# Attention value products restructured to one hi/lo stacked pair of matmuls per head, with scheduling edges around the branch merge and the first output projection

A Trainium2 kernel in Tile, reviewed for correctness before it was run.

## The reference

~~~python
import math
import jax, jax.numpy as jnp
from jax import lax
import numpy as np
D_MODEL = 1024
BATCH = 1
SEQ = 256
DEPTH = 1
HEAD_DIM = 64
A_HEADS = 6
IDX_HEADS = 8
IDX_DIM = 64
A_TOPK_MAX = 256
A_Q_BLOCK = 128
B_SLOTS = 4
B_PATTERNS = ((128, 1), (512, 4), (2048, 16))
B_GROUPS = 3
B_PAD = 2048
B_Q_BLOCK = 64
C_HEADS = 6
C_BLOCK = 256
C_TOPK = 3
C_Q_CHUNK = 32
N_BUCKETS = 32
MAX_DISTANCE = 2048
N_BIAS_HEADS = A_HEADS + B_GROUPS * B_SLOTS + C_HEADS
D_FF = 4 * D_MODEL
PLE_DIM = 256
N_BRANCH = 3
ALPHA = (2 * DEPTH) ** 0.25
BETA = (8 * DEPTH) ** -0.25
LN_EPS = 1e-5
NEG = -1e30
IN_WIDTHS = (
    A_HEADS * HEAD_DIM, HEAD_DIM, HEAD_DIM,
    IDX_HEADS * IDX_DIM, IDX_DIM, IDX_HEADS,
    B_GROUPS * B_SLOTS * HEAD_DIM, B_SLOTS * HEAD_DIM, B_SLOTS * HEAD_DIM,
    C_HEADS * HEAD_DIM, C_HEADS * HEAD_DIM, C_HEADS * HEAD_DIM,
)
D_IN = sum(IN_WIDTHS)
SPLIT_POINTS = tuple(int(c) for c in np.cumsum(IN_WIDTHS)[:-1])
kernel_name = "hybrid_dsa_dilated_moba_deepnorm"
def layer_norm(x, g, b):
    xf = x.astype(jnp.float32)
    mu = jnp.mean(xf, axis=-1, keepdims=True)
    var = jnp.mean(jnp.square(xf - mu), axis=-1, keepdims=True)
    return ((xf - mu) * lax.rsqrt(var + LN_EPS) * g + b).astype(x.dtype)
def rel_bucket(dist):
    n = jnp.maximum(dist, 0)
    max_exact = N_BUCKETS // 2
    nf = jnp.maximum(n, 1).astype(jnp.float32)
    large = max_exact + (jnp.log(nf / max_exact) / math.log(MAX_DISTANCE / max_exact)
                         * (N_BUCKETS - max_exact)).astype(jnp.int32)
    large = jnp.minimum(large, N_BUCKETS - 1)
    return jnp.where(n < max_exact, n, large)
def masked_softmax(logits, mask):
    return jax.nn.softmax(jnp.where(mask, logits.astype(jnp.float32), NEG), axis=-1)
def dsa_mixer(q, k, v, iq, ik, iw, bias_tab):
    bsz, s_len = q.shape[0], q.shape[1]
    topk = min(A_TOPK_MAX, s_len // 4)
    scale = HEAD_DIM ** -0.5
    iscale = IDX_DIM ** -0.5
    kpos = jnp.arange(s_len)
    qloc = jnp.arange(A_Q_BLOCK)
    def block(t0):
        qb = lax.dynamic_slice_in_dim(q, t0, A_Q_BLOCK, axis=1)
        iqb = lax.dynamic_slice_in_dim(iq, t0, A_Q_BLOCK, axis=1)
        iwb = lax.dynamic_slice_in_dim(iw, t0, A_Q_BLOCK, axis=1)
        tpos = t0 + qloc
        sc = jnp.einsum('bqhd,bsd->bqhs', iqb, ik) * iscale
        index = jnp.einsum('bqh,bqhs->bqs', iwb, jax.nn.relu(sc)).astype(jnp.float32)
        causal = kpos[None, :] <= tpos[:, None]
        index = jnp.where(causal[None], index, -jnp.inf)
        _, sel = lax.top_k(index, topk)
        ksel = jax.vmap(lambda kb, ib: kb[ib])(k, sel)
        vsel = jax.vmap(lambda vb, ib: vb[ib])(v, sel)
        dist = tpos[None, :, None] - sel
        bias = jnp.moveaxis(bias_tab[rel_bucket(dist)], -1, 2)
        logits = jnp.einsum('bqhd,bqkd->bqhk', qb, ksel).astype(jnp.float32) * scale + bias
        probs = masked_softmax(logits, (dist >= 0)[:, :, None, :])
        return jnp.einsum('bqhk,bqkd->bqhd', probs.astype(v.dtype), vsel)
    starts = jnp.arange(s_len // A_Q_BLOCK) * A_Q_BLOCK
    out = lax.map(block, starts)
    return jnp.moveaxis(out, 0, 1).reshape(bsz, s_len, A_HEADS * HEAD_DIM)
def dilated_mixer(q, k, v, bias_tab):
    bsz, s_len = q.shape[0], q.shape[1]
    scale = HEAD_DIM ** -0.5
    kp = jnp.pad(k, ((0, 0), (B_PAD, 0), (0, 0), (0, 0)))
    vp = jnp.pad(v, ((0, 0), (B_PAD, 0), (0, 0), (0, 0)))
    qloc = jnp.arange(B_Q_BLOCK)
    def block(t0):
        qb = lax.dynamic_slice_in_dim(q, t0, B_Q_BLOCK, axis=1)
        tpos = t0 + qloc
        maxes, denoms, outs = [], [], []
        for g, (win, dil) in enumerate(B_PATTERNS):
            offs = jnp.arange(win // dil + 1) * dil
            kc = lax.dynamic_slice_in_dim(kp, t0 + B_PAD - win, B_Q_BLOCK + win, axis=1)
            vc = lax.dynamic_slice_in_dim(vp, t0 + B_PAD - win, B_Q_BLOCK + win, axis=1)
            lidx = qloc[:, None] + win - offs[None, :]
            kg = kc[:, lidx]
            vg = vc[:, lidx]
            bias = bias_tab[rel_bucket(offs), g * B_SLOTS:(g + 1) * B_SLOTS].T
            logits = jnp.einsum('bqhd,bqjhd->bqhj', qb[:, :, g], kg).astype(jnp.float32) * scale + bias
            valid = (tpos[:, None] - offs[None, :]) >= 0
            logits = jnp.where(valid[None, :, None, :], logits, NEG)
            m = jnp.max(logits, axis=-1, keepdims=True)
            e = jnp.exp(logits - m)
            den = jnp.sum(e, axis=-1, keepdims=True)
            outs.append(jnp.einsum('bqhj,bqjhd->bqhd', (e / den).astype(v.dtype), vg))
            maxes.append(m)
            denoms.append(den)
        m_all = jnp.stack(maxes)
        wts = jnp.stack(denoms) * jnp.exp(m_all - jnp.max(m_all, axis=0, keepdims=True))
        wts = wts / jnp.sum(wts, axis=0, keepdims=True)
        return jnp.sum(wts.astype(v.dtype) * jnp.stack(outs), axis=0)
    starts = jnp.arange(s_len // B_Q_BLOCK) * B_Q_BLOCK
    out = lax.map(block, starts)
    return jnp.moveaxis(out, 0, 1).reshape(bsz, s_len, B_SLOTS * HEAD_DIM)
def moba_mixer(q, k, v, bias_tab):
    bsz, s_len, n_h, dh = q.shape
    scale = dh ** -0.5
    nblk = -(-s_len // C_BLOCK)
    pad = nblk * C_BLOCK - s_len
    kp = jnp.pad(k, ((0, 0), (0, pad), (0, 0), (0, 0)))
    vp = jnp.pad(v, ((0, 0), (0, pad), (0, 0), (0, 0)))
    kb = kp.reshape(bsz, nblk, C_BLOCK, n_h, dh)
    k_mean = jnp.mean(kb, axis=2)
    kbh = jnp.moveaxis(kb, 3, 1)
    vbh = jnp.moveaxis(vp.reshape(bsz, nblk, C_BLOCK, n_h, dh), 3, 1)
    ntop = min(C_TOPK, nblk)
    bi = jnp.arange(bsz)[:, None, None, None]
    hi = jnp.arange(n_h)[None, None, :, None]
    tab_h = bias_tab.T
    kin = jnp.arange(C_BLOCK)
    qloc = jnp.arange(C_Q_CHUNK)
    def chunk(t0):
        qc = lax.dynamic_slice_in_dim(q, t0, C_Q_CHUNK, axis=1)
        tpos = t0 + qloc
        cur = t0 // C_BLOCK
        gate = jnp.einsum('bqhd,bnhd->bqhn', qc, k_mean).astype(jnp.float32)
        gate = jnp.where(jnp.arange(nblk) < cur, gate, -jnp.inf)
        _, sel = lax.top_k(gate, ntop)
        ksel = kbh[bi, hi, sel]
        vsel = vbh[bi, hi, sel]
        dist_sel = tpos[None, :, None, None, None] - (sel[..., None] * C_BLOCK + kin)
        bias_sel = tab_h[hi[..., None], rel_bucket(dist_sel)]
        l_sel = jnp.einsum('bqhd,bqhnkd->bqhnk', qc, ksel).astype(jnp.float32) * scale + bias_sel
        valid_sel = jnp.broadcast_to((sel < cur)[..., None], l_sel.shape)
        kown = lax.dynamic_slice_in_dim(kp, cur * C_BLOCK, C_BLOCK, axis=1)
        vown = lax.dynamic_slice_in_dim(vp, cur * C_BLOCK, C_BLOCK, axis=1)
        dist_own = tpos[:, None] - (cur * C_BLOCK + kin)[None, :]
        bias_own = jnp.moveaxis(bias_tab[rel_bucket(dist_own)], -1, 1)[None]
        l_own = jnp.einsum('bqhd,bkhd->bqhk', qc, kown).astype(jnp.float32) * scale + bias_own
        valid_own = jnp.broadcast_to((dist_own >= 0)[None, :, None, :], l_own.shape)
        n_sel = ntop * C_BLOCK
        logits = jnp.concatenate([l_sel.reshape(bsz, C_Q_CHUNK, n_h, n_sel), l_own], axis=-1)
        mask = jnp.concatenate([valid_sel.reshape(bsz, C_Q_CHUNK, n_h, n_sel), valid_own], axis=-1)
        probs = masked_softmax(logits, mask).astype(v.dtype)
        p_sel = probs[..., :n_sel].reshape(bsz, C_Q_CHUNK, n_h, ntop, C_BLOCK)
        p_own = probs[..., n_sel:]
        return (jnp.einsum('bqhnk,bqhnkd->bqhd', p_sel, vsel)
                + jnp.einsum('bqhk,bkhd->bqhd', p_own, vown))
    starts = jnp.arange(s_len // C_Q_CHUNK) * C_Q_CHUNK
    out = lax.map(chunk, starts)
    return jnp.moveaxis(out, 0, 1).reshape(bsz, s_len, n_h * dh)
def setup_inputs(seed: int = 0) -> dict:
    key = jax.random.key(seed)
    ks = jax.random.split(key, 20)
    def nrm(k, shape, fan_in, gain=1.0):
        return jax.random.normal(k, shape, jnp.float32) * (gain * fan_in ** -0.5)
    def small(k, shape, s=0.02):
        return jax.random.normal(k, shape, jnp.float32) * s
    a_w = A_HEADS * HEAD_DIM
    b_w = B_SLOTS * HEAD_DIM
    c_w = C_HEADS * HEAD_DIM
    return {
        "x": jax.random.normal(ks[0], (BATCH, SEQ, D_MODEL), jnp.float32),
        "p": jax.random.normal(ks[1], (DEPTH, BATCH, SEQ, PLE_DIM), jnp.float32),
        "w_in": nrm(ks[2], (DEPTH, D_MODEL, D_IN), D_MODEL),
        "w_gate": nrm(ks[3], (DEPTH, D_MODEL, N_BRANCH * D_MODEL), D_MODEL),
        "w_br_a": nrm(ks[4], (DEPTH, a_w, D_MODEL), a_w, BETA),
        "w_br_b": nrm(ks[5], (DEPTH, b_w, D_MODEL), b_w, BETA),
        "w_br_c": nrm(ks[6], (DEPTH, c_w, D_MODEL), c_w, BETA),
        "w_out": nrm(ks[7], (DEPTH, D_MODEL, D_MODEL), D_MODEL, BETA),
        "ln1_g": 1.0 + small(ks[8], (DEPTH, D_MODEL)),
        "ln1_b": small(ks[9], (DEPTH, D_MODEL)),
        "w_up": nrm(ks[10], (DEPTH, D_MODEL, D_FF), D_MODEL, BETA),
        "w_down": nrm(ks[11], (DEPTH, D_FF, D_MODEL), D_FF, BETA),
        "w_ple_gate": nrm(ks[12], (DEPTH, D_MODEL, D_MODEL), D_MODEL),
        "w_ple": nrm(ks[13], (DEPTH, PLE_DIM, D_MODEL), PLE_DIM, BETA),
        "ln2_g": 1.0 + small(ks[14], (DEPTH, D_MODEL)),
        "ln2_b": small(ks[15], (DEPTH, D_MODEL)),
        "rel_bias": small(ks[16], (N_BUCKETS, N_BIAS_HEADS), 0.1),
    }
def reference(x, p, w_in, w_gate, w_br_a, w_br_b, w_br_c, w_out, ln1_g, ln1_b,
              w_up, w_down, w_ple_gate, w_ple, ln2_g, ln2_b, rel_bias):
    bsz, s_len, _ = x.shape
    bias_a = rel_bias[:, :A_HEADS]
    bias_b = rel_bias[:, A_HEADS:A_HEADS + B_GROUPS * B_SLOTS]
    bias_c = rel_bias[:, A_HEADS + B_GROUPS * B_SLOTS:]
    for i in range(DEPTH):
        proj = x @ w_in[i]
        aq, ak, av, iq, ik, iw, bq, bk, bv, cq, ck, cv = jnp.split(proj, SPLIT_POINTS, axis=-1)
        o_a = dsa_mixer(aq.reshape(bsz, s_len, A_HEADS, HEAD_DIM), ak, av,
                        iq.reshape(bsz, s_len, IDX_HEADS, IDX_DIM), ik, iw, bias_a)
        o_b = dilated_mixer(bq.reshape(bsz, s_len, B_GROUPS, B_SLOTS, HEAD_DIM),
                            bk.reshape(bsz, s_len, B_SLOTS, HEAD_DIM),
                            bv.reshape(bsz, s_len, B_SLOTS, HEAD_DIM), bias_b)
        o_c = moba_mixer(cq.reshape(bsz, s_len, C_HEADS, HEAD_DIM),
                         ck.reshape(bsz, s_len, C_HEADS, HEAD_DIM),
                         cv.reshape(bsz, s_len, C_HEADS, HEAD_DIM), bias_c)
        gates = jax.nn.sigmoid(x @ w_gate[i]).reshape(bsz, s_len, N_BRANCH, D_MODEL)
        merged = (gates[:, :, 0] * (o_a @ w_br_a[i])
                  + gates[:, :, 1] * (o_b @ w_br_b[i])
                  + gates[:, :, 2] * (o_c @ w_br_c[i]))
        x = layer_norm(ALPHA * x + merged @ w_out[i], ln1_g[i], ln1_b[i])
        h = jnp.square(jax.nn.relu(x @ w_up[i])) @ w_down[i]
        ple = jax.nn.sigmoid(x @ w_ple_gate[i]) * (p[i] @ w_ple[i])
        x = layer_norm(ALPHA * x + h + ple, ln2_g[i], ln2_b[i])
    return x
_drawn_inputs = setup_inputs
def setup_inputs(seed=0):
    import zlib
    import numpy as np
    out = dict(_drawn_inputs(seed))
    spreads = {}
    factors = {'ln1_g': 23.368,
     'ln1_b': 22.182,
     'ln2_g': 23.767,
     'ln2_b': 23.732,
     'rel_bias': 8.0,
     'p': 3.133,
     'w_ple_gate': 4.668,
     'w_ple': 3.118}
    for name, (base, spread) in spreads.items():
        noise = np.random.default_rng([zlib.crc32(name.encode()), seed]).standard_normal(out[name].shape)
        drawn = base * np.exp(spread * noise) if base else spread * noise
        out[name] = __import__('jax').numpy.asarray(drawn.astype(out[name].dtype))
    for name, factor in factors.items():
        out[name] = (out[name] * factor).astype(out[name].dtype)
    return out
~~~

## The kernel before

This version passed the check below.

~~~python
import math
from contextlib import ExitStack
import numpy as np
import concourse.bass as bass
import concourse.tile as tile
from concourse import mybir
from concourse._compat import with_exitstack
from concourse.masks import make_identity
F32 = mybir.dt.float32
F32R = mybir.dt.float32r
ALU = mybir.AluOpType
AF = mybir.ActivationFunctionType
AX = mybir.AxisListType
PSUM = bass.MemoryType.PSUM
DRAM = bass.MemoryType.DRAM
D = 1024
S = 256
KT = D // 128
DH = 64
N_BUCKETS = 32
MAX_DISTANCE = 2048
N_BIAS = 24
TOPK = 64
ALPHA = 2.0 ** 0.25
EPS = 1e-5
NEG = -1e30
GONE = -3e38
N_U = 384
COPIES = 23
AQ, AK, AV, IQ, IK, IW, BQ, BK, BV, CQ, CK, CV = (
    0, 384, 448, 512, 1024, 1088, 1096, 1864, 2120, 2376, 2760, 3144)
AHEAD = 4
QUADS = 3
LAST = 6
FIRST = 4
DV = 640
TASKS = ("4 va 5 g 6 7 g 8 g g 9 g 10 11 g 12 g g vb g 13 14 g g 15 16 g g 17 18 g g "
         "19 g c g c 20 g c g c 21 g c g c g g g c c a a a a o o o o").split()
class Weights:
    def __init__(self, tc, raw, part):
        self.tc, self.nc = tc, tc.nc
        self.raw, self.part = raw, part
        self.units, self.done, self.parts, self.after = [], 0, {}, ()
    def add(self, src, n, hi=None, lo=None, stage=None, by="v", urgent=0):
        i = len(self.units)
        self.units.append((src, n, hi, lo, stage, by, urgent))
        return i
    def _split(self, i):
        nc = self.nc
        src, n, hi, lo, r, by, _ = self.units[i]
        if callable(src):
            r = src()
        else:
            if r is None:
                r = self.raw.tile([128, 1024], F32, name="raw", tag="raw")[:, :n]
            nc.sync.dma_start(r, src)
        if hi is None:
            hi = self.part.tile([128, 1024], F32R, name="whi", tag="whi")[:, :n]
            lo = self.part.tile([128, 1024], F32R, name="wlo", tag="wlo")[:, :n]
        nc.scalar.copy(hi, r)
        cut = ((nc.vector, slice(None)),) if by == "v" else (
            (nc.vector, slice(0, by * n // 1024)), (nc.gpsimd, slice(by * n // 1024, n)))
        for e, c in cut:
            e.tensor_tensor(lo[:, c], r[:, c], hi[:, c].bitcast(F32), op=ALU.subtract)
        self.parts[i] = (hi, lo)
    def get(self, i, ahead=AHEAD):
        while self.done <= min(i + ahead, len(self.units) - 1):
            with ExitStack() as held:
                held.enter_context(self.tc.high_priority(offset=self.units[self.done][-1]))
                for ins in self.after:
                    held.enter_context(self.tc.issue_after(ins))
                self._split(self.done)
            self.done += 1
        return self.parts.pop(i)
@with_exitstack
def hybrid_layer(ctx: ExitStack, tc: tile.TileContext, x0, xn, pT, wqk, wva, wvb, wg, wbc, wba,
                 wout, wup, wdq, wdn, wpg, wple, lnrow, rel, mask, out):
    nc = tc.nc
    pe, act, dve, pool = nc.tensor, nc.scalar, nc.vector, nc.gpsimd
    keep = ctx.enter_context(tc.tile_pool(name="keep", bufs=1))
    raw = ctx.enter_context(tc.tile_pool(name="raw", bufs=5))
    part = ctx.enter_context(tc.tile_pool(name="part", bufs=5))
    qpool = ctx.enter_context(tc.tile_pool(name="q", bufs=8))
    dram = ctx.enter_context(tc.tile_pool(name="dr", bufs=1, space=DRAM))
    mm = ctx.enter_context(tc.tile_pool(name="mm", bufs=3, space=PSUM))
    banks = ctx.enter_context(tc.tile_pool(name="banks", bufs=1, space=PSUM))
    W = Weights(tc, raw, part)
    def turns(ids):
        while True:
            for i in ids:
                yield banks.tile([128, 512], F32, name=f"b{i}", tag=f"b{i}")
    ps_s, ps_t, ps_v, ps_a = turns((0, 1, 2)), turns((3,)), turns((4,)), turns((0, 1, 3, 2, 4))
    ident = keep.tile([128, 128], F32, name="ident")
    make_identity(nc, ident)
    half = keep.tile([128, 1], F32, name="half")
    warm = keep.tile([128, 1], F32, name="warm")
    ph = keep.tile([128, 2, S], F32R, name="ph")
    pl = keep.tile([128, 2, S], F32R, name="pl")
    pool.memset(half, -0.5)
    with tc.high_priority(offset=1000):
        act.activation(warm, half, AF.Exp)
    t = banks.tile([128, 512], F32, name="b4", tag="b4")
    for _ in range(13):
        pe.transpose(t[:, 0:128], ident, ident)
    def prod(ps, a, b, first, last, order=((0, 0), (0, 1), (1, 0))):
        for i, (x, y) in enumerate(order):
            pe.matmul(ps, lhsT=a[x], rhs=b[y], start=first and i == 0, stop=last and i == 2)
    HIGH_LAST = (0, 0), (1, 0), (0, 1)
    def gemm(ps, units, xs, k=0):
        for u in units:
            hi, lo = W.get(u)
            for o in range(0, hi.shape[1], 128):
                prod(ps, (hi[:, o:o + 128], lo[:, o:o + 128]), xs[k], k == 0, k == len(xs) - 1,
                     HIGH_LAST)
                k += 1
    mid = ctx.enter_context(ExitStack())
    pm = mid.enter_context(tc.tile_pool(name="pm", bufs=1))
    one = ctx.enter_context(ExitStack())
    right = lambda n, b: one.enter_context(tc.tile_pool(name=n, bufs=b, side="right"))
    p1, k1, kp = (right(n, b) for n, b in (("p1", 1), ("k1", 2), ("kp", 3)))
    xh = p1.tile([128, KT, S], F32R, name="xh")
    xl = p1.tile([128, KT, S], F32R, name="xl")
    xs = [(xh[:, k], xl[:, k]) for k in range(KT)]
    n_u = [0]
    def add(*a):
        i = n_u[0]
        n_u[0] += 1
        return W.add(*a, by=DV if i < 58 else "v")
    G = pm.tile([128, 24, S], F32, name="G")
    pm.tile([128, 8], F32, name="apart")
    u_q = [[] for _ in range(FIRST)]
    u_g, u_bc, u_ba, u_out = [], [], [], []
    for t in TASKS:
        if t == "va":
            u_va = [add(wva[i], 656) for i in range(4)]
        elif t == "vb":
            u_vb = [add(wvb[i], 768) for i in range(4)]
        elif t in "gcao":
            u, w, n = {"g": (u_g, wg, 1024), "c": (u_bc, wbc, 640), "a": (u_ba, wba, 768),
                       "o": (u_out, wout, 1024)}[t]
            u.append([add(w[len(u)], n)])
        else:
            u_q.append([add(wqk[int(t) - FIRST], 1024)])
    def toeplitz(h0, step):
        t = tp.tile([128, 3, 256], F32, name="T", tag="T")
        for i in range(3):
            nc.sync.dma_start(t[:, i], bass.AP(
                tensor=tabd.tensor,
                offset=tabd.offset + (h0 + i * step) * COPIES * N_U + 127,
                ap=[[N_U - 16, 8], [N_U - 1, 16], [1, 256]]))
        return t
    pth = [p1.tile([128, 512], F32R, name=f"pth{i}") for i in range(2)]
    ptl = [p1.tile([128, 512], F32R, name=f"ptl{i}") for i in range(2)]
    for t in pth + ptl:
        pool.memset(t[:, 0:128].bitcast(F32), 0.0)
    idx = p1.tile([128, 384], F32, name="idx")
    am = p1.tile([128, 384], F32, name="am")
    pool.memset(idx, 0.0)
    pool.affine_select(idx[:, 0:128], idx[:, 0:128], pattern=[[-1, 128]], compare_op=ALU.is_ge,
                       fill=NEG, base=0, channel_multiplier=1)
    pool.affine_select(idx[:, 128:384], idx[:, 128:384], pattern=[[-1, 256]],
                       compare_op=ALU.is_ge, fill=NEG, base=128, channel_multiplier=1)
    QC = (slice(0, 128), slice(128, 384))
    def mmbank(shape):
        t = mm.tile([128, 512], F32, name="mm", tag="mm")
        return t[:, 0:256] if shape == 256 else t
    last, low, added = [None], [None], [None]
    def q_pair(ps, scale=-0.125):
        q = qpool.tile([128, 2, S], F32R, name="q", tag="q")
        last[0] = act.mul(q[:, 0], ps, scale).ins
        low[0] = dve.scalar_tensor_tensor(q[:, 1], ps, scale, q[:, 0].bitcast(F32),
                                          op0=ALU.mult, op1=ALU.subtract).ins
        return q
    def k_pair(a, b=None):
        k = (kp if b is None else k1).tile([128, 2, S], F32R, name="k", tag="k")
        for d, ps in ((slice(0, 128), a),) if b is None else ((slice(0, 64), a),
                                                             (slice(64, 128), b)):
            last[0] = act.copy(k[d, 0], ps).ins
            dve.tensor_tensor(k[d, 1], ps, k[d, 0].bitcast(F32), op=ALU.subtract)
        return k
    n_g, n_c = [0], [0]
    def fill(what):
        for w in what:
            if w == "g":
                ps = mmbank(256)
                gemm(ps, u_g[n_g[0]], xs)
                act.activation(G[:, n_g[0]], ps, AF.Tanh, scale=0.5)
                n_g[0] += 1
                continue
            f = n_c[0]
            n_c[0] += 1
            hi, lo = W.get(u_bc[f][0])
            ps = mmbank(512).rearrange("p (i s) -> p i s", i=2)
            for i, (k0, k1) in enumerate(((3, 5), (5, 8))):
                for k in range(k0, k1):
                    c = slice((k - 3) * 128, (k - 2) * 128)
                    prod(ps[:, i], (hi[:, c], lo[:, c]), (op[:, k, 0], op[:, k, 1]), k == k0,
                         k == k1 - 1)
            g = G[:, 3 * f + 1:3 * f + 3]
            dve.scalar_tensor_tensor(g, g, 1.0, ps, op0=ALU.add, op1=ALU.mult)
            dve.tensor_tensor(g[:, 0], g[:, 0], g[:, 1], op=ALU.add)
    def feat(f):
        ps = mmbank(256)
        gemm(ps, u_q[f], xs)
        if f > 4:
            next(side, None)
        return ps
    def logits(q, k):
        ss = [next(ps_s)[:, 0:384] for _ in range(2)]
        with tc.high_priority(offset=500):
            for b in range(2):
                c = slice(b * 128, (b + 1) * 128)
                for i, (x, y) in enumerate(((1, 0), (0, 0), (0, 1))):
                    for h in (1, 0):
                        d = slice(64 * h, 64 * h + 64)
                        m = pe.matmul(ss[h][:, QC[b]], lhsT=q[d, x, c],
                                      rhs=k[d, y, 0:128 * (b + 1)], start=i == 0, stop=i == 2)
                        if b or i or not h:
                            tc.keep_in_program_order(m)
        return ss
    V = p1.tile([128, 2, 11, 128], F32R, name="V")
    iw = p1.tile([128, 2, 8], F32, name="iw")
    op = pm.tile([128, 8, 2, S], F32R, name="op")
    def values(units, n, h0, heads, withiw):
        pss = [mmbank(512) for _ in range(2)]
        for i in range(4):
            hi, lo = W.get(units[i])
            for j in range(2):
                k = 2 * i + j
                c = slice(j * n, (j + 1) * n)
                for b in range(2):
                    t = slice(b * 128, (b + 1) * 128)
                    prod(pss[b][:, :n], (xh[:, k, t], xl[:, k, t]), (hi[:, c], lo[:, c]),
                         k == 0, k == KT - 1)
        v_out(pss, n, h0, heads, withiw)
    def v_out(pss, n, h0, heads, withiw):
        for b in range(2):
            src = pss[b][:, :heads * DH].rearrange("p (h d) -> p h d", d=DH)
            if withiw:
                act.copy(iw[:, b], pss[b][:, heads * DH:n])
            act.copy(V[:, b, h0:h0 + heads, 0:DH], src)
            dve.tensor_tensor(V[:, b, h0:h0 + heads, DH:128], src,
                              V[:, b, h0:h0 + heads, 0:DH].bitcast(F32), op=ALU.subtract)
    n_pt = [0]
    def attend(P, vh, o, h):
        hi, lo = pth[n_pt[0] % 2], ptl[n_pt[0] % 2]
        n_pt[0] += 1
        t = next(ps_t)
        pe.transpose(t[:, 0:128], P[:, 256:384], ident)
        pe.transpose(t[:, 128:256], P[:, 0:128], ident)
        pe.transpose(t[:, 256:384], P[:, 128:256], ident)
        act.copy(hi[:, 128:512], t[:, 0:384])
        dve.tensor_tensor(lo[:, 128:512], t[:, 0:384], hi[:, 128:512].bitcast(F32),
                          op=ALU.subtract)
        v = next(ps_v)
        pe.matmul(v[:, 0:S], lhsT=V[:, 0, vh], rhs=hi[:, 256:512], start=True, stop=False)
        pe.matmul(v[:, 0:S], lhsT=V[:, 0, vh], rhs=lo[:, 256:512], start=False, stop=False)
        pe.matmul(v[:, 0:S], lhsT=V[:, 1, vh], rhs=hi[:, 0:256], start=False, stop=False)
        pe.matmul(v[:, 0:S], lhsT=V[:, 1, vh], rhs=lo[:, 0:256], start=False, stop=True)
        x = wk2.tile([64, S], F32, name="ov", tag="ov")
        act.copy(x, v[64:128, 0:S])
        dve.tensor_tensor(o[64 * h:64 * h + 64], v[0:64, 0:S], x, op=ALU.add)
    def pair_out(o, kt):
        act.copy(op[:, kt, 0], o)
        dve.tensor_tensor(op[:, kt, 1], o, op[:, kt, 0].bitcast(F32), op=ALU.subtract)
    def scale_rows(P, den):
        r = sm.tile([128, 2], F32, name="r", tag="r")
        dve.reciprocal(r, den)
        for b in range(2):
            act.mul(P[:, QC[b]], P[:, QC[b]], r[:, b:b + 1])
    def head(s, t0, t1, vh, o, h):
        e = wk.tile([128, 384], F32, name="e", tag="e")
        mx = sm.tile([128, 2], F32, name="mx", tag="mx")
        den = sm.tile([128, 2], F32, name="den", tag="den")
        for b, t in enumerate((t0, t1)):
            dve.tensor_tensor_reduce(e[:, QC[b]], s[h][:, QC[b]], t, op0=ALU.add, op1=ALU.min,
                                     scale=1.0, scalar=-GONE, accum_out=mx[:, b:b + 1])
        for b in range(2):
            act.activation(e[:, QC[b]], e[:, QC[b]], AF.Exp, bias=mx[:, b:b + 1], scale=-1.0,
                           accum_out=den[:, b:b + 1])
        scale_rows(e, den)
        attend(e, vh, o, h)
    def slots(qs, k, Ts, vh, o):
        es = [wk2.tile([128, 3, 384], F32, name="eb", tag="eb") for _ in range(2)]
        mxs = [sm.tile([128, 2, 3], F32, name="mxb", tag="mxb") for _ in range(2)]
        for g in range(3):
            s = logits(qs[g], k)
            for h in range(2):
                for b, t in enumerate((Ts[h][:, g, 128:256], Ts[h][:, g, :])):
                    dve.tensor_tensor_reduce(es[h][:, g, QC[b]], s[h][:, QC[b]], t, op0=ALU.add,
                                             op1=ALU.min, scale=1.0, scalar=-GONE,
                                             accum_out=mxs[h][:, b, g:g + 1])
        for h in range(2):
            e = es[h]
            m = sm.tile([128, 2], F32, name="mx", tag="mx")
            den = sm.tile([128, 2], F32, name="den", tag="den")
            dve.tensor_reduce(m, mxs[h], axis=AX.X, op=ALU.min)
            for b in range(2):
                act.activation(e[:, :, QC[b]], e[:, :, QC[b]], AF.Exp, bias=m[:, b:b + 1],
                               scale=-1.0, accum_out=den[:, b:b + 1])
            pool.tensor_tensor(e[:, 0], e[:, 0], e[:, 1], op=ALU.add)
            added[0] = pool.tensor_tensor(e[:, 0], e[:, 0], e[:, 2], op=ALU.add).ins
            scale_rows(e[:, 0], den)
            attend(e[:, 0], vh + h, o, h)
    def bias_table():
        tab, gone = (pm.tile([N_BIAS, N_U], F32, name=n) for n in ("tab", "gone"))
        pool.dma_start(tab, rel)
        pool.dma_start(gone, mask)
        return tab, gone
    tab, gone = bias_table()
    with ExitStack() as begin:
        st = begin.enter_context(tc.tile_pool(name="st", bufs=1, side="right"))
        sh, sl = (st.tile([128, KT, FIRST * 128], F32R, name=n) for n in ("sh", "sl"))
        g0 = G.rearrange("p i s -> p (i s)").rearrange("p (k c) -> p k c", k=KT)
        cut = [((0, 384), (384, 768)) if k == 0 else ((0, 768),) for k in range(KT)]
        with tc.high_priority(offset=1000):
            for k in range(KT):
                for i, (a, b) in enumerate(cut[k]):
                    e = nc.scalar if i else nc.sync
                    e.dma_start(g0[:, k, a:b], x0[k, :, a:b])
            for k in range(KT):
                act.copy(xh[:, k], g0[:, k, 0:S])
                for a, b in cut[k]:
                    a = max(a, S)
                    act.copy(sh[:, k, a - S:b - S], g0[:, k, a:b])
                dve.tensor_tensor(xl[:, k], g0[:, k, 0:S], xh[:, k].bitcast(F32), op=ALU.subtract)
                dve.tensor_tensor(sl[:, k], g0[:, k, S:], sh[:, k].bitcast(F32), op=ALU.subtract)
        first = [next(ps_s if f < 3 else ps_t)[:, 0:S] for f in range(FIRST)]
        for k in range(KT):
            for i, (w, x) in enumerate(((sh, xh), (sh, xl), (sl, xh))):
                for f in range(FIRST):
                    pe.matmul(first[f], lhsT=w[:, k, 128 * f:128 * f + 128], rhs=x[:, k],
                              start=k == i == 0, stop=k == KT - 1 and i == 2)
        iq = [q_pair(ps, 0.125) for ps in first]
    tp, wk, wk2, sm = (right(n, b) for n, b in (("tp", 3), ("wk", 3), ("wk2", 2), ("sm", 6)))
    with tc.issue_after(low[0]):
        dve.tensor_tensor(tab, gone, tab, op=ALU.subtract)
    ps = feat(4)
    kI, kA = k_pair(ps[0:64], ps[0:64]), k_pair(ps[64:128], ps[64:128])
    tabd = dram.tile([N_BIAS, COPIES, N_U], F32, name="tabd")
    with tc.issue_after(last[0]):
        act.dma_start(tabd, tab[:, None, :].to_broadcast([N_BIAS, COPIES, N_U]))
    values(u_va, 328, 0, 5, True)
    for j in range(4):
        s = logits(iq[j], kI)
        r = wk2.tile([128, 768], F32, name="ri", tag="eb")
        r = r.rearrange("p (h k) -> p h k", h=2)
        for h in range(2):
            act.activation(r[:, h], s[h], AF.Relu)
            for b in range(2):
                n = 2 * j + h
                dve.scalar_tensor_tensor(idx[:, QC[b]], r[:, h, QC[b]], iw[:, b, n:n + 1],
                                         idx[:, QC[b]], op0=ALU.mult, op1=ALU.add)
    def topk():
        for r in range(TOPK // 8):
            for b in range(2):
                m8 = sm.tile([128, 8], F32, name="m8", tag="m8")
                dve.max(m8, idx[:, QC[b]])
                dve.match_replace(idx[:, QC[b]], in_to_replace=m8, in_values=idx[:, QC[b]],
                                  imm_value=GONE)
            yield
        dve.tensor_scalar(am, idx, -2e38, -NEG, op0=ALU.is_gt, op1=ALU.mult)
    side = topk()
    def opair():
        return wk2.tile([128, S], F32, name="o", tag="o")
    for j in range(2):
        ps = feat(5 + 4 * j)
        k = k_pair(ps)
        fill("g")
        qs = []
        for g in range(3):
            qs.append(q_pair(feat(6 + 4 * j + g)))
            if g:
                fill("g")
        o = opair()
        Ts = [toeplitz(6 + 2 * j + h, 4) for h in range(2)]
        slots(qs, k, Ts, 1 + 2 * j, o)
        pair_out(o, 3 + j)
        fill("g")
    pr = wk2.tile([128, 2, S], F32, name="pr", tag="eb")
    nc.sync.dma_start(pr, pT)
    act.copy(ph, pr)
    dve.tensor_tensor(pl, pr, ph.bitcast(F32), op=ALU.subtract)
    values(u_vb, 384, 5, 6, False)
    fill("g")
    for j in range(3):
        ps = feat(13 + 2 * j)
        k = k_pair(ps)
        q = q_pair(feat(14 + 2 * j))
        s = logits(q, k)
        o = opair()
        for h in range(2):
            n = 2 * j + h
            if n % 3 == 0:
                T = toeplitz(18 + n, 1)
            head(s, T[:, n % 3, 128:256], T[:, n % 3], 5 + n, o, h)
            fill("g")
        pair_out(o, 5 + j)
    for _ in side:
        pass
    T, held = None, added[0]
    for j in range(3):
        q = q_pair(feat(19 + j))
        s = logits(q, kA)
        o = opair()
        for h in range(2):
            n = 2 * j + h
            if n % 3 == 0:
                T = toeplitz(n, 1)
            ta = wk.tile([128, 384], F32, name="ta", tag="ta")
            with tc.issue_after(held):
                pool.tensor_tensor(ta[:, 0:128], T[:, n % 3, 128:256], am[:, 0:128], op=ALU.add)
                pool.tensor_tensor(ta[:, 128:384], T[:, n % 3], am[:, 128:384], op=ALU.add)
            head(s, ta[:, 0:128], ta[:, 128:384], 0, o, h)
            fill("gc")
        pair_out(o, j)
    fill("gggcc")
    one.close()
    p2 = ctx.enter_context(tc.tile_pool(name="p2", bufs=1, side="right", reuse_waits="tile"))
    NP = 32 - 4 * QUADS
    n1, n2 = 1536 * QUADS, 1536 * QUADS + 4096
    hA = p2.tile([128, n2 + 512 * NP], F32R, name="hT")
    hQ = hA[:, 0:n1].rearrange("p (u m a j t) -> p u m a j t", u=QUADS, m=3, a=2, j=2)
    hS = hA[:, n1:n2].rearrange("p (u a m j t) -> p u a m j t", u=2, a=2, m=4, j=2)
    hT = hA[:, n2:].rearrange("p (f a s) -> p f a s", a=2, s=S)
    PL = p2.tile([128, 2, D], F32, name="PL")
    p2.tile([128, 72], F32, name="below")
    wo = hA[:, 0:8192].rearrange("p (k a c) -> p k a c", k=4, a=2)
    u_out = [u[0] for u in u_out]
    u_out += [add(wout[4 + i], 1024, wo[:, i, 0], wo[:, i, 1]) for i in range(4)]
    u_ple = [add(wple[i], 1024) for i in range(2)]
    u_pg = [add(wpg[i], 1024) for i in range(8)]
    u_up = [[add(wup[i], 1024)] for i in range(32)]
    H = (slice(0, 512), slice(512, 1024))
    class Wide:
        def __init__(self, units, stat, cut=(((0, 512), (512, 1024)),) * 2):
            self.units, self.stat, self.cut, self.ws = units, stat, cut, {}
            self.acc = [[next(ps_a)[:, 0:hi - lo] for lo, hi in c] for c in cut]
        def go(self, k, b, c):
            h, l = self.stat(k, b)
            cs = slice(*self.cut[b][c])
            hi, lo = self.ws[k]
            prod(self.acc[b][c], (h, l), (hi[:, cs], lo[:, cs]), k == 0, k == len(self.units) - 1)
        def step(self, k, ahead=AHEAD, bs=(0, 1)):
            if k not in self.ws:
                self.ws[k] = W.get(self.units[k], ahead)
            for b in bs:
                for c in range(len(self.cut[b])):
                    self.go(k, b, c)
        def finish(self, ks, done, spare):
            for k in ks:
                self.ws[k] = W.get(self.units[k], min(AHEAD, ks[-1] - k + spare))
            for b in range(2):
                for c in range(len(self.cut[b])):
                    for k in ks:
                        self.go(k, b, c)
                    done(b, c, self.acc[b][c])
    T2 = (slice(0, 128), slice(128, 256))
    mt = []
    def merge(p):
        hi, lo = W.get(u_ba[p][0])
        ps = mmbank(512).rearrange("p (f s) -> p f s", f=2)
        for f in range(2):
            for k in range(3):
                c = slice((3 * f + k) * 128, (3 * f + k + 1) * 128)
                prod(ps[:, f], (hi[:, c], lo[:, c]), (op[:, k, 0], op[:, k, 1]), k == 0, k == 2)
        g6 = G[:, 6 * p:6 * p + 6].rearrange("p (f i) s -> p f i s", f=2)
        g = g6[:, :, 0]
        dve.scalar_tensor_tensor(g, g, 1.0, ps, op0=ALU.add, op1=ALU.mult)
        dve.tensor_tensor(g, g, g6[:, :, 1], op=ALU.add)
        for f in range(2):
            m = qpool.tile([128, 2, S], F32R, name="q", tag="q")
            act.mul(m[:, 0], g[:, f], 0.5)
            dve.scalar_tensor_tensor(m[:, 1], g[:, f], 0.5, m[:, 0].bitcast(F32), op0=ALU.mult,
                                     op1=ALU.subtract)
            mt.append(m)
    outp = Wide(u_out, lambda k, b: (mt[k][:, 0, T2[b]], mt[k][:, 1, T2[b]]))
    for p in range(4):
        merge(p)
    for k in range(4):
        outp.step(k)
    mid.close()
    p3 = ctx.enter_context(tc.tile_pool(name="p3", bufs=1, reuse_waits="tile"))
    w2 = ctx.enter_context(tc.tile_pool(name="w2", bufs=2, reuse_waits="tile"))
    s2 = ctx.enter_context(tc.tile_pool(name="s2", bufs=4, reuse_waits="tile"))
    Y = p3.tile([128, 2, D], F32, name="Y")
    x1 = p3.tile([128, 2, KT, 2, 128], F32R, name="x1")
    rows1 = p3.tile([128, 2, D], F32, name="rows", tag="rows")
    def row_load(t, i):
        act.dma_start(t, lnrow[i:i + 2].rearrange("r d -> (r d)").partition_broadcast(128)
                      .rearrange("p (r d) -> p r d", r=2))
    act.dma_start(PL, xn)
    row_load(rows1, 0)
    st = {}
    def stats(y, b, c, n):
        if c == 0:
            st[b] = s2.tile([128, 3, 6], F32, name="st", tag="st")
        dve.bn_stats(st[b][:, c], y)
        if c < n - 1:
            return None
        mv = s2.tile([128, 2], F32, name="mv", tag="mv")
        rs = s2.tile([128, 1], F32, name="rs", tag="rs")
        dve.bn_aggr(mv, st[b][:, 0:n])
        dve.tensor_scalar(rs, mv[:, 1:2], EPS, None, op0=ALU.add)
        pool.tensor_tensor(rs, rs, half, op=ALU.pow)
        return mv, rs
    def norm(dst, y, mr, rows, cs):
        mv, rs = mr
        dve.scalar_tensor_tensor(dst, y, mv[:, 0:1], rows[:, 0, cs], op0=ALU.subtract,
                                 op1=ALU.mult)
        dve.scalar_tensor_tensor(dst, dst, rs, rows[:, 1, cs], op0=ALU.mult, op1=ALU.add)
    def ln1(b, c, acc):
        dve.scalar_tensor_tensor(Y[:, b, H[c]], PL[:, b, H[c]], ALPHA, acc, op0=ALU.mult,
                                 op1=ALU.add)
        mr = stats(Y[:, b, H[c]], b, c, 2)
        if c == 0:
            return
        for c in range(2):
            norm(Y[:, b, H[c]], Y[:, b, H[c]], mr, rows1, H[c])
            ps = next(ps_a).rearrange("p (k t) -> p k t", t=128)
            k0 = 4 * c
            for k in range(4):
                pe.transpose(ps[:, k], Y[:, b, (k0 + k) * 128:(k0 + k + 1) * 128], ident)
            hi = x1[:, b, k0:k0 + 4, 0]
            i0 = act.copy(hi, ps)
            i1 = dve.tensor_tensor(x1[:, b, k0:k0 + 4, 1], ps, hi.bitcast(F32), op=ALU.subtract)
        if b == 1:
            W.after = (i0.ins, i1.ins)
    outp.finish((4, 5, 6, 7), ln1, 5)
    wp = [W.get(u, 0) for u in u_ple]
    for b in range(2):
        t = slice(b * 128, (b + 1) * 128)
        for c in range(2):
            cs = slice(c * 512, (c + 1) * 512)
            ps = mmbank(512)
            for k in range(2):
                prod(ps, (ph[:, k, t], pl[:, k, t]), (wp[k][0][:, cs], wp[k][1][:, cs]),
                     k == 0, k == 1)
            act.mul(PL[:, b, cs], ps, 0.5)
    def ple(b, c, acc):
        sg = w2.tile([128, 1024], F32, name="s", tag="s", bufs=1)[:, H[c]]
        act.activation(sg, acc, AF.Tanh, scale=0.5)
        p = PL[:, b, H[c]]
        dve.scalar_tensor_tensor(p, sg, 1.0, p, op0=ALU.add, op1=ALU.mult)
        dve.scalar_tensor_tensor(p, Y[:, b, H[c]], ALPHA, p, op0=ALU.mult, op1=ALU.add)
    pg = Wide(u_pg, lambda k, b: (x1[:, b, k, 0], x1[:, b, k, 1]))
    for b in range(2):
        for k in range(3):
            pg.step(k, 2 if k == 2 else 0, (b,))
    for k in range(3, 8):
        pg.step(k)
        W.after = ()
    for b in range(2):
        for c in range(2):
            ple(b, c, pg.acc[b][c])
    four = p3.tile([128, 2, D], F32, name="rows", tag="rows")
    four = four.rearrange("p i (b m t) -> p i b m t", b=2, m=4)
    sums = []
    for f in range(32):
        ps = mmbank(512).rearrange("p (b a t) -> p b a t", b=2, a=2)
        hi, lo = W.get(u_up[f][0])
        cs = [slice(k * 128, (k + 1) * 128) for k in range(KT)]
        for k in range(KT):
            pe.matmul(ps, lhsT=hi[:, cs[k]], rhs=x1[:, :, k], start=k == 0, stop=False)
        for k in range(KT):
            pe.matmul(ps[:, :, 0], lhsT=lo[:, cs[k]], rhs=x1[:, :, k, 0], start=False,
                      stop=k == KT - 1)
        r = w2.tile([128, 2, 128], F32, name="r", tag="r")
        dve.tensor_reduce(r, ps.rearrange("p b a t -> p b t a"), axis=AX.X, op=ALU.add)
        act.activation(r, r, AF.Relu)
        u, m = divmod(f, 4)
        if u >= QUADS:
            q = w2.tile([128, S], F32, name="q2", tag="q2")
            act.activation(q, r.rearrange("p b t -> p (b t)"), AF.Square)
            h = hT[:, f - 4 * QUADS]
            act.copy(h[:, 0], q)
            dve.tensor_tensor(h[:, 1], q, h[:, 0].bitcast(F32), op=ALU.subtract)
            continue
        g = four[:, u % 2]
        act.activation(g[:, :, m], r, AF.Square)
        if m % 2 == 0:
            continue
        hi, lo, y = ((hQ[:, u, 0, 0], hQ[:, u, 0, 1], g[:, 0, 0:2]) if m == 1 else
                     (hQ[:, u, 1:3, 0], hQ[:, u, 1:3, 1], g[:, :, 2:4]))
        act.copy(hi, y)
        dve.tensor_tensor(lo, y, hi.bitcast(F32), op=ALU.subtract)
        if m == 1:
            continue
        a11, a21, a12, a22 = g[:, 0, 0:2], g[:, 1, 0:2], g[:, 0, 2:4], g[:, 1, 2:4]
        z = w2.tile([128, 4, 2, 128], F32, name="s", tag="s", bufs=1)
        for o, a, b, f2 in ((0, a21, a22, ALU.add), (2, a11, a21, ALU.subtract),
                            (1, z[:, 0], a11, ALU.subtract), (3, a12, z[:, 1], ALU.subtract)):
            dve.tensor_tensor(z[:, o], a, b, op=f2)
        if u < 2:
            parts = [(z, hS[:, u, 0], hS[:, u, 1])]
            sums.append([(hS[:, u, 0, i], hS[:, u, 1, i]) for i in range(4)])
        else:
            ts = [[qpool.tile([128, 2, S], F32R, name="q", tag="q")
                   .rearrange("p m (j t) -> p m j t", j=2) for _ in range(2)] for _ in range(2)]
            parts = [(z[:, 2 * i:2 * i + 2], *ts[i]) for i in range(2)]
            sums.append([(ts[i // 2][0][:, i % 2], ts[i // 2][1][:, i % 2]) for i in range(4)])
        for y, hi, lo in parts:
            act.copy(hi, y)
            dve.tensor_tensor(lo, y, hi.bitcast(F32), op=ALU.subtract)
    rows2 = p3.tile([128, 2, D], F32, name="rows", tag="rows")
    row_load(rows2, 2)
    xw = x1.rearrange("p b k a s -> p (b k a s)").rearrange("p (k a c) -> p k a c", k=2, a=2)
    def quad(u):
        t = {}
        def load(*names):
            for n in names:
                t[n] = raw.tile([128, 1024], F32, name="raw", tag="raw")
                nc.sync.dma_start(t[n], wdq[u, "abcd".index(n)])
            return t[names[0]]
        def less(n, x, y):
            p = p3 if n == "t1" else raw
            t[n] = p.tile([128, 1024], F32, name="raw", tag="raw")
            dve.tensor_tensor(t[n], t[x], t[y], op=ALU.subtract)
            return t[n]
        A = [(hQ[:, u, m, 0], hQ[:, u, m, 1]) for m in range(3)]
        Z = sums[u]
        return [(lambda: load("a", "b"), A[0], "P1"), (lambda: less("t1", "b", "a"), Z[0], "P5"),
                (lambda: load("c"), Z[3], "12"), (lambda: less("t3", "c", "b"), Z[2], "P7"),
                (lambda: less("t2", "c", "t1"), Z[1], "P6"), (lambda: load("d"), A[1], "11"),
                (lambda: less("t4", "d", "t2"), A[2], "21")]
    todo = [x for u in range(QUADS) for x in quad(u)]
    plain = list(range(NP))
    order = []
    while todo:
        order += todo[:3] + plain[:2]
        todo, plain = todo[3:], plain[2:]
    order += plain
    left = {"P1": 2 * QUADS, "P5": 2 * QUADS, "P6": 2 * QUADS, "P7": 2 * QUADS,
            "11": 2 * QUADS + NP, "12": 2 * QUADS + NP, "21": 2 * QUADS + NP, "22": NP - LAST}
    u_dn = []
    for x in order:
        if type(x) is tuple:
            u_dn.append(add(x[0], 1024))
        elif x < NP - 2:
            u_dn.append(add(wdn[x], 1024))
        else:
            i = x - NP + 2
            u_dn.append(add(wdn[x], 1024, xw[:, i, 0], xw[:, i, 1]))
    acc = {}
    def bank(n):
        if n not in acc:
            acc[n] = next(ps_a) if len(acc) < 5 else mmbank(512)
            return acc[n], True
        return acc[n], False
    def onto(n, a, b):
        ps, first = bank(n)
        left[n] -= 1
        prod(ps, a, b, first, left[n] == 0)
    def rows_of(x, b):
        return hT[:, x, 0, T2[b]], hT[:, x, 1, T2[b]]
    CUT = ((0, 512), (512, 1024)), ((0, 512), (512, 768), (768, 1024))
    early = len(order) - LAST
    for i in range(early):
        x = order[i]
        hi, lo = W.get(u_dn[i])
        if type(x) is tuple:
            for j in range(2):
                onto(x[2], (x[1][0][:, j], x[1][1][:, j]), (hi[:, H[j]], lo[:, H[j]]))
            continue
        for n, b, c in (("11", 0, 0), ("12", 0, 1), ("21", 1, 0), ("22", 1, 1)):
            onto(n, rows_of(x, b), (hi[:, H[c]], lo[:, H[c]]))
    ws = [W.get(u_dn[i], min(AHEAD, len(order) - 1 - i + AHEAD)) for i in range(early, len(order))]
    p1, p5, p6, p7 = (acc["P" + n] for n in "1567")
    u2, u3 = Y[:, 0, H[0]], Y[:, 0, H[1]]
    blk = [[PL[:, b, H[c]] for c in range(2)] for b in range(2)]
    tt = lambda o, a, b: dve.tensor_tensor(o, a, b, op=ALU.add)
    tt(blk[0][0], p1, blk[0][0])
    act.copy(u3, p1)
    tt(u2, p6, u3)
    tt(u3, p7, u2)
    tt(u2, p5, u2)
    tt(blk[0][1], u2, blk[0][1])
    tt(blk[1][0], u3, blk[1][0])
    tt(u3, p5, u3)
    tt(blk[1][1], u3, blk[1][1])
    end = [[acc["11"], acc["12"]], [acc["21"]] + [next(ps_a)[:, 0:256] for _ in range(2)]]
    tt(blk[1][1], acc["22"], blk[1][1])
    def ln2(b, c, acc):
        cs = slice(*CUT[b][c])
        dve.tensor_tensor(Y[:, b, cs], acc, PL[:, b, cs], op=ALU.add)
        mr = stats(Y[:, b, cs], b, c, len(CUT[b]))
        if c < len(CUT[b]) - 1:
            return
        for cs in H if b == 0 else (slice(0, 640), slice(640, 1024)):
            norm(Y[:, b, cs], Y[:, b, cs], mr, rows2, cs)
            nc.sync.dma_start(out[b * 128:(b + 1) * 128, cs], Y[:, b, cs])
    for b in range(2):
        for c in range(len(CUT[b])):
            cs = slice(*CUT[b][c])
            for i, (hi, lo) in enumerate(ws):
                prod(end[b][c], rows_of(order[early + i], b), (hi[:, cs], lo[:, cs]),
                     i == 0 and b == 1 and c > 0, i == LAST - 1)
            ln2(b, c, end[b][c])
def _buckets():
    n = np.arange(S)
    nf = np.maximum(n, 1).astype(np.float32)
    half = N_BUCKETS // 2
    large = half + (np.log(nf / np.float32(half)) / np.float32(math.log(MAX_DISTANCE / half))
                    * np.float32(N_BUCKETS - half)).astype(np.int32)
    return np.where(n < half, n, np.minimum(large, N_BUCKETS - 1))
def _far():
    d = 255 - np.arange(N_U)
    far = np.zeros((N_BIAS, N_U), np.float32)
    far[:, d < 0] = -NEG
    for g, (win, dil) in enumerate(((128, 1), (512, 4), (2048, 16))):
        far[6 + 4 * g:10 + 4 * g, ~((d >= 0) & (d <= win) & (d % dil == 0))] = -NEG
    return far
def _cols(w, cols):
    w = w[:, cols]
    n = w.shape[1] // 128
    kt = w.shape[0] // 128
    return w.reshape(kt, 128, n, 128).transpose(2, 1, 0, 3).reshape(n, 128, kt * 128)
def _layout(x, p, w_in, w_gate, w_br_a, w_br_b, w_br_c, w_out, ln1_g, ln1_b, w_up, w_down,
            w_ple_gate, w_ple, ln2_g, ln2_b, rel_bias):
    x = x[0]
    w_in = w_in[0]
    ar = lambda o, n: np.arange(o, o + n)
    pair = lambda base, j: ar(base + 128 * j, 128)
    iq = np.concatenate([pair(IQ, j) for j in range(4)])
    feats = []
    feats.append(np.concatenate([ar(IK, 64), ar(AK, 64)]))
    for j in range(2):
        feats.append(pair(BK, j))
        feats += [ar(BQ + g * 256 + j * 128, 128) for g in range(3)]
    for j in range(3):
        feats += [pair(CK, j), pair(CQ, j)]
    feats += [pair(AQ, j) for j in range(3)]
    va = np.concatenate([ar(AV, 64), ar(BV, 256), ar(IW, 8)])
    vb = ar(CV, 384)
    def moving(w, j):
        n = w.shape[1]
        kt = w.shape[0] // 128
        return w.reshape(kt // j, j, 128, n).transpose(0, 2, 1, 3).reshape(kt // j, 128, j * n)
    gate = np.concatenate([ar(b * D + f * 128, 128) for f in range(8) for b in range(3)])
    br = np.concatenate([w_br_a[0], w_br_b[0], w_br_c[0]], axis=0)
    br = _cols(br, np.arange(D))
    wd = w_down[0].reshape(32, 128, D)
    arrays = {
        "x0": np.concatenate([x.T.reshape(KT, 128, S), w_in[:, iq].reshape(KT, 128, 512)], axis=2),
        "xn": x.reshape(2, 128, D).transpose(1, 0, 2),
        "pT": p[0, 0].T.reshape(2, 128, S).transpose(1, 0, 2),
        "wqk": _cols(w_in, np.concatenate(feats)),
        "wva": moving(w_in[:, va], 2),
        "wvb": moving(w_in[:, vb], 2),
        "wg": _cols(w_gate[0], gate),
        "wbc": br[:, :, 384:],
        "wba": br[:, :, :384].reshape(4, 2, 128, 384).transpose(0, 2, 1, 3).reshape(4, 128, 768),
        "wout": w_out[0].reshape(8, 128, D),
        "wup": _cols(w_up[0], np.arange(4 * D)),
        "wdq": wd[:4 * QUADS].reshape(QUADS, 2, 2, 128, 2, 512)[:, [0, 0, 1, 1], :, :, [0, 1, 1, 0]]
        .transpose(1, 0, 3, 2, 4).reshape(QUADS, 4, 128, D),
        "wdn": wd[4 * QUADS:],
        "wpg": w_ple_gate[0].reshape(8, 128, D),
        "wple": w_ple[0].reshape(2, 128, D),
        "lnrow": np.stack([ln1_g[0], ln1_b[0], ln2_g[0], ln2_b[0]]),
        "rel": rel_bias[_buckets()[np.maximum(255 - np.arange(N_U), 0)]].T,
        "mask": _far(),
    }
    return {n: np.ascontiguousarray(a) for n, a in arrays.items()}
def kernel(**inputs):
    import concourse.bacc as bacc
    from concourse.bass_utils import run_bass_kernel_spmd
    laid = _layout(**{n: np.asarray(a) for n, a in inputs.items()})
    nc = bacc.Bacc("TRN2", target_bir_lowering=False, num_devices=1)
    arrays, args = {}, []
    for n, a in laid.items():
        arrays[f"in_{n}_dram"] = a
        args.append(nc.dram_tensor(f"in_{n}_dram", a.shape, F32, kind="ExternalInput").ap())
    args.append(nc.dram_tensor("out_0_dram", (S, D), F32, kind="ExternalOutput").ap())
    with tile.TileContext(nc, schedule_with_timeline_sim=True) as tc:
        hybrid_layer(tc, *args)
    r = run_bass_kernel_spmd(nc, [arrays], core_ids=[0])
    return np.asarray(r.results[0]["out_0_dram"]).reshape(1, S, D)
~~~

## The change

The change shortens the probability-times-value step of every head. The transposed high and low probability parts now sit in one tile, so one 512-column matmul covers the first key block and one 256-column matmul adds the second, without multiplying a zero-padded block. The high-part and low-part products land in separate halves of one bank and are summed afterwards on ScalarE and VectorE. In the merge phase, weight splits and the loads of `xn` and the norm rows are queued behind merge instructions so that they do not delay the merge chain.

~~~diff
--- before.py
+++ after.py
@@ -148,12 +148,9 @@
                 tensor=tabd.tensor,
                 offset=tabd.offset + (h0 + i * step) * COPIES * N_U + 127,
                 ap=[[N_U - 16, 8], [N_U - 1, 16], [1, 256]]))
         return t
-    pth = [p1.tile([128, 512], F32R, name=f"pth{i}") for i in range(2)]
-    ptl = [p1.tile([128, 512], F32R, name=f"ptl{i}") for i in range(2)]
-    for t in pth + ptl:
-        pool.memset(t[:, 0:128].bitcast(F32), 0.0)
+    pts = [p1.tile([128, 2, 384], F32R, name=f"pt{i}") for i in range(2)]
     idx = p1.tile([128, 384], F32, name="idx")
     am = p1.tile([128, 384], F32, name="am")
     pool.memset(idx, 0.0)
     pool.affine_select(idx[:, 0:128], idx[:, 0:128], pattern=[[-1, 128]], compare_op=ALU.is_ge,
@@ -242,25 +239,23 @@
             dve.tensor_tensor(V[:, b, h0:h0 + heads, DH:128], src,
                               V[:, b, h0:h0 + heads, 0:DH].bitcast(F32), op=ALU.subtract)
     n_pt = [0]
     def attend(P, vh, o, h):
-        hi, lo = pth[n_pt[0] % 2], ptl[n_pt[0] % 2]
+        pt = pts[n_pt[0] % 2]
         n_pt[0] += 1
         t = next(ps_t)
-        pe.transpose(t[:, 0:128], P[:, 256:384], ident)
-        pe.transpose(t[:, 128:256], P[:, 0:128], ident)
-        pe.transpose(t[:, 256:384], P[:, 128:256], ident)
-        act.copy(hi[:, 128:512], t[:, 0:384])
-        dve.tensor_tensor(lo[:, 128:512], t[:, 0:384], hi[:, 128:512].bitcast(F32),
-                          op=ALU.subtract)
-        v = next(ps_v)
-        pe.matmul(v[:, 0:S], lhsT=V[:, 0, vh], rhs=hi[:, 256:512], start=True, stop=False)
-        pe.matmul(v[:, 0:S], lhsT=V[:, 0, vh], rhs=lo[:, 256:512], start=False, stop=False)
-        pe.matmul(v[:, 0:S], lhsT=V[:, 1, vh], rhs=hi[:, 0:256], start=False, stop=False)
-        pe.matmul(v[:, 0:S], lhsT=V[:, 1, vh], rhs=lo[:, 0:256], start=False, stop=True)
-        x = wk2.tile([64, S], F32, name="ov", tag="ov")
-        act.copy(x, v[64:128, 0:S])
-        dve.tensor_tensor(o[64 * h:64 * h + 64], v[0:64, 0:S], x, op=ALU.add)
+        for c in range(3):
+            pe.transpose(t[:, 128 * c:128 * c + 128], P[:, 128 * c:128 * c + 128], ident)
+        act.copy(pt[:, 0], t[:, 0:384])
+        dve.tensor_tensor(pt[:, 1], t[:, 0:384], pt[:, 0].bitcast(F32), op=ALU.subtract)
+        v = next(ps_v).rearrange("p (a s) -> p a s", a=2)
+        pe.matmul(v, lhsT=V[:, 0, vh], rhs=pt[:, :, 0:256], start=True, stop=False)
+        pe.matmul(v[:, :, 128:256], lhsT=V[:, 1, vh], rhs=pt[:, :, 256:384], start=False,
+                  stop=True)
+        x = wk2.tile([64, 2, S], F32, name="ov", tag="ov")
+        act.copy(x, v[64:128])
+        dve.tensor_tensor(x, v[0:64], x, op=ALU.add)
+        dve.tensor_tensor(o[64 * h:64 * h + 64], x[:, 0], x[:, 1], op=ALU.add)
     def pair_out(o, kt):
         act.copy(op[:, kt, 0], o)
         dve.tensor_tensor(op[:, kt, 1], o, op[:, kt, 0].bitcast(F32), op=ALU.subtract)
     def scale_rows(P, den):
@@ -455,9 +450,9 @@
                     for k in ks:
                         self.go(k, b, c)
                     done(b, c, self.acc[b][c])
     T2 = (slice(0, 128), slice(128, 256))
-    mt = []
+    mt, muls = [], []
     def merge(p):
         hi, lo = W.get(u_ba[p][0])
         ps = mmbank(512).rearrange("p (f s) -> p f s", f=2)
         for f in range(2):
@@ -469,17 +464,20 @@
         dve.scalar_tensor_tensor(g, g, 1.0, ps, op0=ALU.add, op1=ALU.mult)
         dve.tensor_tensor(g, g, g6[:, :, 1], op=ALU.add)
         for f in range(2):
             m = qpool.tile([128, 2, S], F32R, name="q", tag="q")
-            act.mul(m[:, 0], g[:, f], 0.5)
-            dve.scalar_tensor_tensor(m[:, 1], g[:, f], 0.5, m[:, 0].bitcast(F32), op0=ALU.mult,
-                                     op1=ALU.subtract)
+            muls.append(act.mul(m[:, 0], g[:, f], 0.5).ins)
+            low = dve.scalar_tensor_tensor(m[:, 1], g[:, f], 0.5, m[:, 0].bitcast(F32),
+                                           op0=ALU.mult, op1=ALU.subtract)
             mt.append(m)
+        if p < 2:
+            W.after = (muls[-1], low.ins)
     outp = Wide(u_out, lambda k, b: (mt[k][:, 0, T2[b]], mt[k][:, 1, T2[b]]))
     for p in range(4):
         merge(p)
     for k in range(4):
         outp.step(k)
+    W.after = ()
     mid.close()
     p3 = ctx.enter_context(tc.tile_pool(name="p3", bufs=1, reuse_waits="tile"))
     w2 = ctx.enter_context(tc.tile_pool(name="w2", bufs=2, reuse_waits="tile"))
     s2 = ctx.enter_context(tc.tile_pool(name="s2", bufs=4, reuse_waits="tile"))
@@ -488,10 +486,11 @@
     rows1 = p3.tile([128, 2, D], F32, name="rows", tag="rows")
     def row_load(t, i):
         act.dma_start(t, lnrow[i:i + 2].rearrange("r d -> (r d)").partition_broadcast(128)
                       .rearrange("p (r d) -> p r d", r=2))
-    act.dma_start(PL, xn)
-    row_load(rows1, 0)
+    with tc.issue_after(muls[5]):
+        act.dma_start(PL, xn)
+        row_load(rows1, 0)
     st = {}
     def stats(y, b, c, n):
         if c == 0:
             st[b] = s2.tile([128, 3, 6], F32, name="st", tag="st")
~~~

## The check

The check is the build for the chip, then a run in the instruction-level simulator with its race detector on. The run must end, and the outputs must be finite and agree with the reference within bounds. The ways it can end:

A. it passes
B. a data race: two accesses to the same memory (SBUF, PSUM or DRAM) that nothing orders, a PSUM bank conflict among them
C. a semaphore race: a wait that different increments can meet, or an increment or clear that is not ordered with a wait and can change what the wait sees
D. deadlock or hang: instructions wait on each other for ever, whether the build finds the cycle, the simulator stops, or the run times out
E. NaN or inf turns up in an output or on the way
F. wrong values: finite, but they differ from the reference by more than the check allows
G. a read of memory that was never written or still holds another tile's data, or an access out of bounds
H. the build refuses the kernel: no space, an operand or instruction that the hardware rules do not allow, or a check of the builder such as low-precision accumulation
I. the chip stops the program with an error

## The review, before the run

**Layout of the transposed probabilities.** `P[:, 0:128]` holds queries 0–127 against keys 0–127. `P[:, 128:256]` and `P[:, 256:384]` hold queries 128–255 against keys 0–127 and 128–255. The loop transposes them in that order. `pt[:, :, 0:256]` is therefore key block 0 against all queries, and `pt[:, :, 256:384]` is key block 1 against queries 128–255. The second matmul writes `v[:, :, 128:256]`, exactly those queries. Queries 0–127 need no second block because of causality, which the old zeroed 128 columns expressed.

**Uninitialised reads.** The removed memsets covered columns that no longer exist. `act.copy(pt[:, 0], ...)` and the subtraction into `pt[:, 1]` fill all 2 × 384 columns before either matmul.

**PSUM accumulation.** `v` is a whole bank, 2 × 256 fp32 = 512 columns, which is the limit. The first matmul has `start=True` over all 512 columns, so every written-bit is set. The second has `start=False` on 2 × 128 of those columns and adds. The Trainium skill (PSUM — Partial Sum Buffer) gives accumulation per written-bit, so a narrower second write is legal. The stop flag covers only part of the group. The up projection already does this: it starts on all of `ps`, stops on `ps[:, :, 0]`, then reads everything.

**Reading `v`.** `act.copy(x, v[64:128])` takes the V-low rows as [64, 2, 256]. VectorE then adds `v[0:64]` in place, and a last add of `x[:, 0]` and `x[:, 1]` writes `o`. This sums all four hi/lo products once. VectorE waits for ScalarE through `x`. The next head's `start=True` on bank `b4` waits for both readers through the tile's reuse. The last add has two SBUF inputs, both starting at partition 0. Its shift of output to partition 64 was already present.

**Reuse of `pts`.** Two tiles alternate, as before. The write for head n+2 waits for the matmuls of head n through Tile's tracking.

**Space.** `p1` falls from 4 × 2048 to 2 × 3072 bytes, a drop of 2048. Tag `ov` rises from 2 × 1024 to 2 × 2048 bytes, a rise of 2048. The right side keeps its total. The temporary `st` pool gains room. `p2` keeps its place at about 84.3 KB against about 126.5 KB on the left, below 208 KiB. Only the old tiles under `hA` and `PL` shift, which changes waits and not bounds.

**Edges and slots.** This deserves the least trust.
- The units run a0–a3, o0–o3, then `wout[4..7]`. With `AHEAD` = 4, `merge(0)` splits o0 while `W.after` is empty.
- `merge(1)` splits o1 behind merge 0's last multiply and low part. `merge(2)` splits o2 behind merge 1's.
- o3 and the four splits in `outp.step` also follow merge 1's.
- With five `part` slots, o1 takes a0's, o2 takes a1's and o3 takes a2's. Each frees after merge 0, 1 and 2 respectively.
- Merge p needs only a_p, `op`, `G`, an `mm` bank and two `q` slots. The eight `mt` tiles replace the eight oldest live `q` slots, all last read by earlier logits.
- No merge needs an o split, so there is no cycle.
- `W.after = ()` is restored before the PLE splits.
- `issue_after(muls[5])` names merge 2's second multiply, on ScalarE like the two DMA issues. Those loads feed only `ln1`, after every merge.
- Raw loads on sync carry no edge. Their slots drain once merges 0, 1 and 2 finish.

**Python details.** `low` in `merge` is local and does not disturb the outer list. `muls` holds `.ins` objects, the form `issue_after` received before.

**Operand rules.** The moving operands are [128, 2, 256] and [128, 2, 128] F32R with a step of 384. The up projection already passes multi-dimensional F32R operands at 512 columns.

**Numerics.** The products are the same, with slightly different fp32 summation order. The top-k index path is untouched.

What remains is a scheduling or slot surprise from the changed timeline.

A 0.90, B 0.01, C 0.01, D 0.03, E 0.005, F 0.015, G 0.01, H 0.02, I 0.00.

Forecast: A

## The result

The version passed the check. It also gave the right result on a Trainium2 chip.

## Which parts matter

Each of these was run through the same check:

- the change without its part at lines 492 to 493 (from `act.dma_start(PL, xn)`) of the kernel before: passed the check

## Why

The riskiest place is the new accumulation in `attend`. `pe.matmul(v, lhsT=V[:, 0, vh], rhs=pt[:, :, 0:256], start=True, stop=False)` writes 2 × 256 fp32 columns, the whole bank, on all 128 partitions. Every column is therefore overwritten and marked written.

The second matmul writes `v[:, :, 128:256]` with `start=False`, so it adds on 2 × 128 of those columns. `start=True` there would have replaced the first key block's sum for queries 128–255. On a chip that slip would give wrong sums (not run).

The group ends on only part of its columns. The kernel before did the same in the up projection: it started on all of `ps`, stopped on `ps[:, :, 0]` and read the whole, and it passed.

The narrow second matmul is right because its slices match the new block order. `P[:, 256:384]` pairs queries 128–255 with keys 128–255. The loop transposes chunks 0, 1, 2 in place, so that block lands in `pt[:, :, 256:384]`. The old code transposed it first; keeping that order under the new slices would have multiplied key block 0 by the wrong probabilities (not run). Queries 0–127 need no second block because causality excludes keys 128–255, so the removed zero columns have no reader left.

`act.copy(pt[:, 0], ...)` and the subtraction into `pt[:, 1]` fill all 768 columns before either matmul. Two `pts` tiles alternate, and Tile's access tracking holds a rewrite until the earlier head's matmuls have read the tile.

The sum keeps all four products. Rows 64–127 of `v` come from the low part of V, and the two column halves from the high and low probabilities. `act.copy(x, v[64:128])`, the in-place VectorE add and `x[:, 0]` plus `x[:, 1]` take each once. VectorE waits for ScalarE through `x`. Both inputs of the last add start at partition 0. The Trainium skill, VectorE: DVE Perf Modes, ties its hang rule to two SBUF inputs in different quadrants, so that rule does not apply.

The right side's total is unchanged. Per partition, `pth` and `ptl` took 8192 bytes and `pts` takes 6144, while `ov` grows from 2048 to 4096.

The merge edges point from later work to earlier work. Before `merge(0)` the splits have reached a3. `merge(0)` splits o0 without an edge. `merge(1)` splits o1 behind merge 0's last multiply and low part. `merge(2)` splits o2, `merge(3)` splits o3 and the steps split `wout[4..7]`, all behind merge 1's.

With five `part` slots, o1, o2 and o3 take those of a0, a1 and a2. In code order, each of these is last read before the split that needs its slot. No merge waits for an o split. An edge from a split to an instruction that itself needed that split would have closed a cycle (not run).

`muls[5]` is merge 2's second multiply, two entries per merge. Its edge on the `xn` and row loads is not what makes the kernel correct: the run without that part also passed.

No run leaves out the edges set through `W.after` or either half of the `attend` rewrite, so the account of those rests on reading. The results shown say nothing about whether the change saves time.

## On a chip

The version gave the right result on a Trainium2 chip, so little is left open for these inputs. The Trainium skill, PSUM — Partial Sum Buffer, says that on trn2 the written-bits act per 32-partition quadrant and column, and that a mistake there raises no error. By the code the first matmul covers all 128 partitions and 512 columns, so that coarser rule gives the same sums here.

## The review in hindsight

The forecast was right. The deciding step was to work out which queries and keys each of the three 128-column chunks holds, and then to match `pt[:, :, 256:384]` with `v[:, :, 128:256]`. With the full-bank `start=True`, that closed the layout, the removed zero columns and the narrower accumulation together. The up projection served as a precedent for the partial stop, which a passing version already contained.

The unit-by-unit count of splits against the five `part` slots was the right way to close the deadlock question. The review gave the edges the least trust. The one run with a part left out concerns an edge there, and shows that the check passes without it.

One thing could have been said more tightly. The count of `part` slots stops at o3, and the review does not say why `wout[4..7]` need none. Those four units are added with `wo[:, i, 0]` and `wo[:, i, 1]` as their targets, so of the `raw` and `part` pools they take only a `raw` slot.

## What to carry to other kernels

When a zero-padded matmul is replaced by a narrower accumulating one, write down which rows and keys each block holds, and check that the first matmul starts every column that is later read, on every partition that is read. When a scratch tile grows and another shrinks in the same region, add up both in bytes per partition. For added scheduling edges, list in code order which splits each edge holds and which slots they take, and check that nothing needed by the instruction they are queued behind is one of them or waits for them. A run without an edge can show that the check passes without it, as it did here for the loads.
